# A change to a kernel

A Trainium2 kernel in raw Bass. Each change is traced through the code before it is run; then its result is given, and at the end why.

## The inputs

From the reference program:

~~~python
D_MODEL = 1024
BATCH = 1
SEQ = 512
DEPTH = 2
N_MEM = 256
A_HEADS = 8
A_HEAD_DIM = 64
A_WIDTH = A_HEADS * A_HEAD_DIM
KV_RANK = 128
IDX_HEADS = 8
IDX_DIM = 32
TOPK_MAX = 256
Q_BLOCK = 128
POOL_WINDOWS = (2, 4, 8, 16)
N_POOL_GROUPS = 4
POOL_GROUP = 64
POOL_WIDTH = N_POOL_GROUPS * POOL_GROUP
C_HEADS = 4
C_HEAD_DIM = 64
C_WIDTH = C_HEADS * C_HEAD_DIM
N_BRANCH = 3
REL_BUCKETS = 32
REL_MAX_DIST = 128
D_FF = 2816
EPS = 1e-6
NEG = -1e30
IN_SPLITS = (A_WIDTH, KV_RANK, IDX_HEADS * IDX_DIM, IDX_DIM, IDX_HEADS,
             POOL_WIDTH, C_WIDTH, N_BRANCH * D_MODEL)
IN_WIDTH = sum(IN_SPLITS)
kernel_name = "hybrid_dsa_pool_memattn_macaron"
_drawn_inputs = setup_inputs
def setup_inputs(seed: int = 0) -> dict:
    key = jax.random.key(seed)
    ks = jax.random.split(key, 24)
    f32 = jnp.float32
    L = DEPTH
    def nrm(k, shape, fan_in):
        return jax.random.normal(k, shape, f32) * fan_in ** -0.5
    def gain(k, shape):
        return 1.0 + 0.05 * jax.random.normal(k, shape, f32)
    return {
        "x": jax.random.normal(ks[0], (BATCH, SEQ, D_MODEL), f32),
        "mem": jax.random.normal(ks[1], (BATCH, N_MEM, D_MODEL), f32),
        "rel_bias": 0.5 * jax.random.normal(ks[2], (REL_BUCKETS, A_HEADS), f32),
        "ffn1_norm": gain(ks[3], (L, D_MODEL)),
        "ffn1_w_in": nrm(ks[4], (L, D_MODEL, 2 * D_FF), D_MODEL),
        "ffn1_w_out": nrm(ks[5], (L, D_FF, D_MODEL), D_FF),
        "mix_norm": gain(ks[6], (L, D_MODEL)),
        "w_in": nrm(ks[7], (L, D_MODEL, IN_WIDTH), D_MODEL),
        "kv_norm": gain(ks[8], (L, KV_RANK)),
        "w_uk": nrm(ks[9], (L, KV_RANK, A_HEADS, A_HEAD_DIM), KV_RANK),
        "w_uv": nrm(ks[10], (L, KV_RANK, A_HEADS, A_HEAD_DIM), KV_RANK),
        "w_pool": nrm(ks[11], (L, N_POOL_GROUPS, POOL_GROUP, POOL_GROUP), POOL_GROUP),
        "pool_scale": gain(ks[12], (L, POOL_WIDTH)),
        "mem_norm": gain(ks[13], (L, D_MODEL)),
        "w_mem_kv": nrm(ks[14], (L, D_MODEL, 2 * C_WIDTH), D_MODEL),
        "w_branch_a": nrm(ks[15], (L, A_WIDTH, D_MODEL), A_WIDTH),
        "w_branch_b": nrm(ks[16], (L, POOL_WIDTH, D_MODEL), POOL_WIDTH),
        "w_branch_c": nrm(ks[17], (L, C_WIDTH, D_MODEL), C_WIDTH),
        "w_out": nrm(ks[18], (L, D_MODEL, D_MODEL), D_MODEL),
        "ffn2_norm": gain(ks[19], (L, D_MODEL)),
        "ffn2_w_in": nrm(ks[20], (L, D_MODEL, 2 * D_FF), D_MODEL),
        "ffn2_w_out": nrm(ks[21], (L, D_FF, D_MODEL), D_FF),
        "final_norm": gain(ks[22], (D_MODEL,)),
    }
def setup_inputs(seed=0):
    import zlib
    import numpy as np
    out = dict(_drawn_inputs(seed))
    spreads = {}
    factors = {'kv_norm': 4.947, 'mem_norm': 8.0}
    for name, (base, spread) in spreads.items():
        noise = np.random.default_rng([zlib.crc32(name.encode()), seed]).standard_normal(out[name].shape)
        drawn = base * np.exp(spread * noise) if base else spread * noise
        out[name] = __import__('jax').numpy.asarray(drawn.astype(out[name].dtype))
    for name, factor in factors.items():
        out[name] = (out[name] * factor).astype(out[name].dtype)
    return out
~~~

## The kernel

This version passes the check below. Parts that the changes do not touch are left out, as marked.

~~~python
import math
from contextlib import ExitStack
import numpy as np
import concourse.bass as bass
from concourse import mybir
F32 = mybir.dt.float32
F32R = mybir.dt.float32r
ALU = mybir.AluOpType
ACT = mybir.ActivationFunctionType
AX = mybir.AxisListType
P = 128
D = 1024
T = 512
L = 2
M = 256
KD = D // P
QB = T // P
H = 8
# ... lines 19 to 26 left out
BUCKETS = 32
# ... lines 28 to 32 left out
WMAX = max(WINDOWS)
# ... lines 34 to 51 left out
def attention_steps():
    s = [("C", qb, hp) for qb in range(QB) for hp in range(2)] + [("B", 0, 0), ("B", 1, 0)]
    s += [("Q", 0, 0), ("Q", 0, 1)]
    late = None
    for qb in range(QB):
        a = [("A", qb, h) for h in range(H)]
        if late:
            a.insert(2, late)
        at = a.index(("A", qb, 3))
        if qb + 1 < QB:
            a.insert(at + 1, ("Q", qb + 1, 0))
            a.append(("Q", qb + 1, 1))
        at = a.index(("A", qb, 3))
        a.insert(at + 4, ("U", qb, 0))
        late = ("U", qb, 1)
        s += a
    return s + [("N", 0, 0)] * 3 + [late]
STEPS = attention_steps()
SOFTMAX = [i for i, s in enumerate(STEPS) if s[0] in "AC"]
N_SOFT = len(SOFTMAX)
# ... lines 72 to 77 stand in the diff
    slots = [("in", i) for i in range(N_IN)]
    for f in range(KD):
        slots += [("in", N_IN + 2 * f), ("in", N_IN + 2 * f + 1), ("bc", f)]
    plan, at, scored = {}, 0, 0
    per_slot = N_SCORES // len(SCORE_SLOTS)
    for s in slots:
        scores, steps = [], []
        if s[0] == "in" and s[1] in SCORE_SLOTS:
            scores = list(range(scored, scored + per_slot))
            scored += per_slot
        if s[0] == "bc" or s[1] >= FIRST_STEPS:
            n = 2 if s[0] == "in" else 1
            steps = list(range(at, min(at + n, len(STEPS))))
            at += len(steps)
        picks = 3 if s[0] == "bc" or s[1] >= SCORE_SLOTS.start + IH // per_slot else 0
        plan[s] = (scores, steps, picks)
    assert scored == N_SCORES
    return slots, plan, [list(range(i, min(i + 2, len(STEPS)))) for i in range(at, len(STEPS), 2)] + [[]]
SLOTS, PLAN, TAIL = slot_plan()
def head(n):
    return 2 * (n % 4) + n // 4
def bucket_of(n):
    exact = BUCKETS // 2
    nf = np.maximum(n, 1).astype(np.float32)
    large = exact + (np.log(nf / np.float32(exact)) / np.float32(math.log(MAXDIST / exact))
                     * np.float32(BUCKETS - exact)).astype(np.int32)
    return np.where(n < exact, n, np.minimum(large, BUCKETS - 1))
def constants():
# ... lines 106 to 109 left out
    for g, w in enumerate(WINDOWS):
        rows = slice(64 * (g % 2), 64 * (g % 2) + 64)
        first = 1.0 / np.minimum(np.arange(1, WMAX + 1), w)
        c[rows, K_COUNT + WMAX * (g // 2):K_COUNT + WMAX * (g // 2) + WMAX] = first
    buckets = bucket_of(np.maximum(255 - np.arange(NBIAS), 0))
    hot = (np.arange(BUCKETS)[:, None] == buckets[None, :]).astype(np.float32)
    return c, hot
def trunk(nc, xT, memT, wA, wB0, wB1, wM, wR, par, const, hot, rel, out, bias_rows):
    ctx = ExitStack()
    with ctx:
        def sb(name, shape, dt=F32, scope=ctx):
            return scope.enter_context(nc.sbuf_tensor(name, shape, dt))
        def sem(name):
            return ctx.enter_context(nc.semaphore(name))
        h = sb("h", [P, KD, T])
        u1H, u1L = sb("u1H", [P, KD, T], F32R), sb("u1L", [P, KD, T], F32R)
# ... lines 126 to 128 left out
        near_bias = sb("near_bias", [P, H, 2 * P])
        far_bias = sb("far_bias", [P, H])
# ... lines 131 to 149 left out
        with ExitStack() as mix:
# ... lines 151 to 159 left out
            qlat = sb("qlat", [P, H, P], F32, mix)
# ... lines 161 to 183 left out
        rel_sb = q[0:BUCKETS, 1, 0:H]
        bias_table = q[0:H, 2, 0:NBIAS]
        def masks(qb):
            return causal if qb == 0 else picks[qb][:, :]
        def gain(at, k):
            return pr[:, bass.ds(at + k, 1)]
        bank = [ctx.enter_context(nc.psum_tensor(f"bank{i}", [P, 512], F32)) for i in range(BANKS)]
        sbank = [ctx.enter_context(nc.psum_tensor(f"sbank{i}", [P, 512], F32)) for i in range(2)]
# ... lines 192 to 201 left out
        unit_used = sem("unit_used")
        evacuated = sem("evacuated")
        sigmoid_ready = sem("sigmoid_ready")
        gated = sem("gated")
        hidden_high = sem("hidden_high")
        hidden_ready = sem("hidden_ready")
        u_high = sem("u_high")
        squared = sem("squared")
        u_ready = sem("u_ready")
        ssq_added = sem("ssq_added")
        norm_sum = sem("norm_sum")
        norm_var = sem("norm_var")
        norm_root = sem("norm_root")
        bias_full = sem("bias_full")
# ... lines 216 to 221 stand in the diff
        mem_high = sem("mem_high")
        mem_ready = sem("mem_ready")
        ik_ready = sem("ik_ready")
        iw_full = sem("iw_full")
        iw_ready = sem("iw_ready")
        ckv_squared = sem("ckv_squared")
        ckv_ready = sem("ckv_ready")
        c_full = sem("c_full")
        c_ready = sem("c_ready")
        s_full = sem("s_full")
        relu_ready = sem("relu_ready")
        score_added = sem("score_added")
        pooled = sem("pooled")
# ... lines 235 to 270 left out
                self.eng, self.s, self.n = eng, s, 0
            def done(self, ins):
                self.n += 1
                ins.then_inc(self.s, 1)
            def wait(self):
                self.eng.wait_ge(self.s, self.n)
            def restart(self):
                if self.n:
                    self.wait()
                self.eng.sem_clear(self.s)
                self.n = 0
        block = ctx.enter_context(nc.Block())
        @block.sync
        def _(sp):
# ... lines 285 to 292 stand in the diff
                        for s in range(RAW_SLOTS):
                            sp.wait_ge(split_done, l * UNITS + j * RAW_SLOTS + (unit + s + 1))
                            n = l * per_layer + j * RAW_SLOTS + (first + s)
                            sp.dma_start(raw[:, s, 0:cols],
                                         src[bass.ds(n, 1), :, :].rearrange("a p n -> p (a n)")
                                         ).then_inc(raw_landed[s], 16)
                def ffn_units(f, unit):
                    units(wA, 88, 44 * f, 24, 1024, unit)
                    if f == 0:
                        sp.dma_start(pr[:, :], par[bass.ds(l, 1), :, :].rearrange("a p n -> p (a n)")
                                     ).then_inc(par_loaded, 16)
                        sp.dma_start(mem[:, :, :], memT).then_inc(mem_loaded, 16)
                    units(wB0, 32, 16 * f, 16, 768, unit + 24)
                    units(wA, 88, 44 * f + 24, 20, 1024, unit + 40)
# ... lines 307 to 309 left out
                with sp.Fori(0, 2) as j:
                    for i in range(12):
                        f, kind = i // 3, i % 3
                        s = (U_GBC + i) % RAW_SLOTS
                        sp.wait_ge(split_done, l * UNITS + j * 12 + (U_GBC + i + 1))
                        if kind < 2:
                            src = wM[bass.ds(l * 48 + j * 8 + (24 + 2 * f + kind), 1), :, :]
                        else:
                            src = wR[bass.ds(l * 16 + j * 4 + f, 1), :, :]
                        sp.dma_start(raw[:, s, 0:1024 if kind < 2 else 512],
# ... lines 320 to 323 left out
            for i in range(4):
                sp.wait_ge(out_ready, 2 * i + 2)
                sp.dma_start(out[:, 2 * i:2 * i + 2, :], gate_a[:, 2 * i:2 * i + 2, :]).then_inc(out_stored[i], 16)
            for i in range(4):
                sp.wait_ge(out_stored[i], 16)
        @block.gpsimd
        def _(pool):
            for _s in range(RAW_SLOTS):
                pool.sem_inc(split_done, 1)
            def split(l, group, unit, slot, cols):
                w = slot % SPLIT_SLOTS
                pool.wait_ge(raw_landed[slot], (l * (UNITS // RAW_SLOTS) + group) * 16 + 16)
                apart(pool, (unit_used, unit + 1))
# ... lines 337 to 341 left out
            with pool.Fori(0, L) as l:
                def units(first, count, cols):
                    with pool.Fori(0, count // RAW_SLOTS) as j:
                        for s in range(RAW_SLOTS):
                            split(l, j + first // RAW_SLOTS, l * UNITS + j * RAW_SLOTS + (first + s), s, cols)
                def ffn_units(first):
                    units(first, 24, 1024)
                    units(first + 24, 16, 768)
                    units(first + 40, 20, 1024)
                    units(first + 60, 16, 640)
                ffn_units(0)
                units(U_MEM, 24, 1024)
                with pool.Fori(0, 2) as j:
                    for i in range(12):
                        split(l, j * 3 + (U_GBC + i) // RAW_SLOTS, l * UNITS + j * 12 + (U_GBC + i),
                              (U_GBC + i) % RAW_SLOTS, 1024 if i % 3 < 2 else 512)
                units(U_BA, KD, 512)
                units(U_WO, KD, 1024)
                ffn_units(U_FFN2)
        @block.tensor
        def _(pe):
            for _s in range(SPLIT_SLOTS):
                pe.sem_inc(unit_used, 1)
            pe.sem_inc(norm_var, 1)
            def take_unit(unit):
# ... lines 367 to 373 stand in the diff
                    a, b = wH[:, w, t * P:(t + 1) * P], wL[:, w, t * P:(t + 1) * P]
# ... lines 375 to 380 stand in the diff
                pe.matmul(obank[:, 0:cols], ones, src, start=True, stop=True).then_inc(norm_sum, 1)
            pe.wait_ge(const_loaded, 16)
            pe.wait_ge(rel_loaded, 32)
            pe.matmul(sbank[0][0:H, 0:NBIAS], rel_sb, q[0:BUCKETS, 0, 0:NBIAS], start=True, stop=True
                      ).then_inc(bias_full, 1)
            with pe.Fori(0, L) as l:
                def ffn(unit, chunk, u_from, hid_from, ssq_count, norm_n):
                    def hidden(j, u, c, first):
                        for i in range(4):
                            n, m = l * UNITS + j * 4 + (u + i), l * CHUNKS + j * 4 + (c + i)
                            take_unit(n)
                            free_bank(m)
                            ready = None
                            if first and i == 0:
                                def ready(k):
                                    pe.wait_ge(u_ready, l * 24 + (u_from + k + 1))
                            exact(bank[i][:, :], i % 2, [(k, k) for k in range(KD)], u0H, u0L,
                                  before=ready).then_inc(unit_used, 1)
                            if first and i == 0:
                                pe.wait_ge(ssq_added, l * 24 + ssq_count)
                                sum_rows(ssq[:, :], l * 5 + norm_n)
                    def outs(u, c, n_hid, hid):
                        half = n_hid // 2
                        with pe.Fori(0, 2) as j:
                            for i in range(4):
                                free_bank(l * CHUNKS + j * 4 + (c + i))
                                for part_ in range(2):
                                    take_unit(l * UNITS + j * 8 + (u + 2 * i + part_))
                                    tiles = [(t, t + half * part_) for t in range(half)]
                                    ready = None
                                    if i == 0:
                                        def ready(k):
                                            pe.wait_ge(hidden_ready, l * 44 + (hid + k + 1))
                                    exact(bank[i][:, :], part_, tiles, hidH, hidL, first=part_ == 0,
                                          last=part_ == 1, before=ready).then_inc(unit_used, 1)
# ... lines 416 to 426 left out
                for i in range(4):
# ... lines 428 to 438 left out
                    else:
                        if i == 2:
                            free_bank(l * CHUNKS + (C_MEM + 3))
                        for mb in range(2):
                            rows = slice(mb * P, (mb + 1) * P)
                            for t in range(4):
                                k = 4 * (i - 2) + t
                                a, b = wH[:, w, t * M:(t + 1) * M], wL[:, w, t * M:(t + 1) * M]
                                dst = bank[2 + mb][:, 0:M]
                                pe.matmul(dst, mem_hi[:, k, rows], a, start=k == 0, stop=False)
                                pe.matmul(dst, mem_hi[:, k, rows], b, start=False, stop=False)
                                mm = pe.matmul(dst, mem_lo[:, k, rows], a, start=False, stop=k == KD - 1)
                    mm.then_inc(unit_used, 1)
# ... lines 452 to 454 left out
                def s_bank_free(use):
# ... lines 456 to 461 left out
                    step, at = STEPS[i][0], KIND_INDEX[i] + 1
                    return n % 2, {"A": lambda: (logits_read, l * 32 + at),
                                   "C": lambda: (exp_done, l * N_SOFT + (SOFTMAX.index(i) + 1)),
                                   "Q": lambda: (qlat_ready, l * 8 + at),
                                   "U": lambda: (ya_ready, l * 8 + at),
                                   "B": lambda: (yb_ready, l * 2 + at)}[step]()
                def score(s):
# ... lines 469 to 476 left out
                    dst = sbank[n]
                    pe.matmul(dst[:, 0:width], iq[g, hd // 4, qb * P:(qb + 1) * P], ik[g, 0:width],
                              start=True, stop=True).then_inc(s_full, 1)
                def logits(i):
                    kind, a, b = STEPS[i]
# ... lines 482 to 486 left out
                    dst = sbank[n]
                    if kind == "C":
# ... lines 489 to 491 left out
                        for j in range(2):
                            mm = pe.matmul(dst[:, j * M:(j + 1) * M], qc[rows, j, a * P:(a + 1) * P],
                                           kc[rows, j, :], start=True, stop=True)
                    elif kind == "B":
                        apart(pe, free, (pooled, l * 4 + 4))
                        for j in range(2):
                            rows = slice(64 * j, 64 * j + 64)
                            mm = pe.matmul(dst[rows, :], pr[rows, W_POOL + 64 * a:W_POOL + 64 * a + 64],
                                           (za, zb)[j][rows, a, :], start=True, stop=True)
                    elif kind == "Q":
                        rows = slice(64 * b, 64 * b + 64)
                        for j in range(4):
                            mm = pe.matmul(dst[:, j * P:(j + 1) * P], pr[rows, W_UK + P * j:W_UK + P * (j + 1)],
                                           q[rows, j, a * P:(a + 1) * P], start=True, stop=True)
                    elif kind == "A":
                        pe.wait_ge(qlat_ready, l * 8 + (2 * a + b // 4 + 1))
                        width = P * (a + 1)
                        mm = pe.matmul(dst[:, 0:width], qlat[:, b, :], ckv[:, 0:width], start=True, stop=True)
                    elif kind == "U":
                        pe.wait_ge(olat_ready, l * 8 + (2 * a + b + 1))
                        for j in range(4):
                            hd = head(4 * b + j)
                            mm = pe.matmul(dst[64 * b:64 * b + 64, j * P:(j + 1) * P],
# ... lines 515 to 517 left out
                def turn(i):
                    kind, a, b = STEPS[i]
                    m = SOFTMAX.index(i)
                    pe.wait_ge(probs_ready, l * N_SOFT + (m + 1))
                    if m:
                        pe.wait_ge(pt_ready, l * N_SOFT + m)
                    else:
                        pe.wait_ge(c_ready, l + 1)
                    n = 4 if kind == "C" else a + 1
                    for kb in range(n):
                        mm = pe.transpose(tbank[:, kb * P:(kb + 1) * P],
                                          probs[:, m % 3, kb * P:(kb + 1) * P], ident)
                    mm.then_inc(t_full, 1)
                def values(i):
                    kind, a, b = STEPS[i]
                    m = SOFTMAX.index(i)
                    pe.wait_ge(pt_ready, l * N_SOFT + (m + 1))
                    if kind == "C":
                        if m:
                            pe.wait_ge(yc_ready, l * 8 + m)
                        for j in range(2):
                            for mb in range(2):
                                mm = pe.matmul(obank[64 * b:64 * b + 64, j * P:(j + 1) * P],
                                               vc[:, mb, (2 * j + b) * HD:(2 * j + b + 1) * HD],
                                               pt[:, m % 2, (2 * j + mb) * P:(2 * j + mb + 1) * P],
                                               start=mb == 0, stop=mb == 1)
                    else:
                        if b % 4 == 0:
                            g = 2 * a + b // 4
                            if g:
                                pe.wait_ge(olat_ready, l * 8 + g)
                            else:
                                pe.wait_ge(yc_ready, l * 8 + 8)
                        region = slice((b % 4) * P, (b % 4) * P + P)
                        for kb in range(a + 1):
# ... lines 553 to 566 stand in the diff
                    kind, i = at
                    if kind == "in":
                        off = i if i < N_IN else N_IN + 3 * ((i - N_IN) // 2) + (i - N_IN) % 2
                        cof = i if i < N_IN else N_IN + 4 * ((i - N_IN) // 2) + (i - N_IN) % 2
                        take_unit(l * UNITS + (U_IN + off))
                        free_bank(l * CHUNKS + (C_IN + cof))
                        ready = None
                        if i == 0:
# ... lines 575 to 582 stand in the diff
                        free_bank(l * CHUNKS + (c + 1))
                        if i == 0:
                            pe.wait_ge(yb_ready, l * 2 + 2)
                            pe.wait_ge(yc_ready, l * 8 + 8)
                        exact(bank[c % BANKS][:, :], w, [(0, 4), (1, 5)], yH, yL)
                        exact(bank[(c + 1) % BANKS][:, :], w, [(2, 6), (3, 7)], yH, yL).then_inc(unit_used, 1)
                    scores, steps, _ = PLAN[at]
                    if at == ("in", 2):
                        apart(pe, (ik_ready, l * 5 + 5))
                        for qb in range(QB):
                            mm = pe.transpose(tbank[:, qb * IH:(qb + 1) * IH], iwT[:, qb * P:(qb + 1) * P],
                                              cst[0:8, K_ID:K_ID + 8])
                        mm.then_inc(iw_full, 1)
                        pe.wait_ge(ckv_squared, l + 1)
                        sum_rows(ckv_sq, l * 5 + 4)
                    if at == ("in", 5):
                        pe.wait_ge(ckv_ready, l + 1)
                        pe.wait_ge(iw_ready, l + 1)
                        for kb in range(QB):
                            mm = pe.transpose(tbank[:, kb * P:(kb + 1) * P], ckv[:, kb * P:(kb + 1) * P], ident)
                        mm.then_inc(c_full, 1)
# ... lines 604 to 614 stand in the diff
                    if f == 0:
                        pe.wait_ge(ya_ready, l * 8 + 8)
                    exact(bank[(C_BA + f) % BANKS][:, :], (U_BA + f) % 2, [(k, k) for k in range(4)],
                          yH, yL).then_inc(unit_used, 1)
                for f in range(KD):
                    take_unit(l * UNITS + (U_WO + f))
                    free_bank(l * CHUNKS + (C_WO + f))
                    ready = None
                    if f == 0:
                        def ready(k):
                            pe.wait_ge(merged_ready, l * KD + (k + 1))
                    exact(bank[(C_WO + f) % BANKS][:, :], (U_WO + f) % 2, [(k, k) for k in range(KD)],
                          u1H, u1L, before=ready).then_inc(unit_used, 1)
                ffn(U_FFN2, C_FFN2, 16, sum(HALF), 24, 5)
# ... lines 629 to 631 left out
        def _(act):
            own = Steps(act, scalar_step)
            def root(n, dst, src):
                act.wait_ge(norm_var, n + 1)
                act.activation(dst, src, ACT.Sqrt).then_inc(norm_root, 1)
            def produce(l, k, n, g, hi):
                act.activation(hi[:, k, :], h[:, k, :], ACT.Copy, scale=g).then_inc(u_high, 1)
                act.wait_ge(ssq_added, n)
                act.activation(sq[:, :], h[:, k, :], ACT.Square).then_inc(squared, 1)
            for i in range(4):
                act.dma_start(h[:, 2 * i:2 * i + 2, :], xT[:, 2 * i:2 * i + 2, :]).then_inc(x_loaded[i], 16)
            act.wait_ge(const_loaded, 16)
            for k in range(KD):
                if k % 2 == 0:
                    act.wait_ge(x_loaded[k // 2], 16)
                act.activation(u0H[:, k, :], h[:, k, :], ACT.Copy,
                               scale=cst[:, K_GAIN + k:K_GAIN + k + 1]).then_inc(u_high, 1)
# ... lines 649 to 654 stand in the diff
            act.dma_start(bias_rows, bass.AP(tensor=bias_table.tensor, offset=bias_table.offset,
                                             ap=[bias_table.ap[0], [0, P], [1, NBIAS]])).then_inc(bias_stored, 16)
            act.wait_ge(bias_stored, 16)
            act.dma_start(near_bias[:, :, :], bass.AP(tensor=bias_rows.tensor, offset=P - 1,
                                                      ap=[[NBIAS - 1, P], [P * NBIAS, H], [1, 2 * P]])
                          ).then_inc(bias_loaded, 16)
            with act.Fori(0, L) as l:
                def ffn(chunk, hid_from, root_n, hi, g, n_from):
                    def hidden(j, c, hid):
                        for i in range(2):
                            act.wait_ge(evacuated, chunk_at(l, c + 2 * i) + j * 4)
                            act.activation(sg[:, 0, :], ta[:, :], ACT.Sigmoid).then_inc(sigmoid_ready, 1)
                            apart(act, (gated, l * 44 + j * 2 + (hid + i + 1)))
                            act.activation(hidH[:, bass.ds(j * 2 + i, 1), :].rearrange("p a t -> p (a t)"),
# ... lines 669 to 681 left out
                def last_half(chunk, n_from, g, hi):
                    with act.Fori(0, KD) as k:
                        apart(act, (evacuated, chunk_at(l, chunk + 52) + k))
                        kk = bass.ds(k, 1)
                        row = lambda t: t[:, kk, :].rearrange("p a t -> p (a t)")
                        act.activation(row(hi), row(h), ACT.Copy, scale=gain(g, k)).then_inc(u_high, 1)
                        apart(act, (ssq_added, l * 24 + k + n_from))
                        act.activation(sq[:, :], row(h), ACT.Square).then_inc(squared, 1)
                ffn(0, 0, 1, u1H, G_MIX, 8)
# ... lines 691 to 694 left out
                last_half(0, 8, G_MIX, u1H)
                root(l * 5 + 3, tb[:, :], ta[:, :])
                def exps(i):
                    kind, a, b = STEPS[i]
# ... lines 699 to 702 left out
                    if kind == "A":
                        m = SOFTMAX.index(i)
# ... lines 705 to 709 left out
                    elif kind == "C":
                        m = SOFTMAX.index(i)
# ... lines 712 to 733 left out
                def normalise(i):
                    kind, a, b = STEPS[i]
                    m = SOFTMAX.index(i)
                    act.wait_ge(sum_inverted, l * N_SOFT + (m + 1))
                    parts = [(0, P * (a + 1))] if kind == "A" else [(0, M), (M, 2 * M)]
                    for j, (x, y) in enumerate(parts):
# ... lines 740 to 742 left out
                def take_turned(i):
                    kind, a, b = STEPS[i]
                    m = SOFTMAX.index(i)
                    width = 4 * P if kind == "C" else P * (a + 1)
# ... lines 747 to 750 left out
                def take_values(i):
                    kind, a, b = STEPS[i]
                    m = SOFTMAX.index(i)
                    if kind == "C":
                        act.wait_ge(v_full, l * N_SOFT + (m + 1))
                        rows = slice(64 * b, 64 * b + 64)
                        act.activation(yH[rows, 6:8, a * P:(a + 1) * P],
                                       obank[rows, 0:2 * P].rearrange("p (a t) -> p a t", t=P),
                                       ACT.Copy).then_inc(yc_high, 1)
                    elif b % 4 == 3:
                        act.wait_ge(v_full, l * N_SOFT + (m + 1))
                        act.activation(olat, obank[:, :], ACT.Copy).then_inc(olat_ready, 1)
                def group(now, last):
                    last = [i for i in last if i in SOFTMAX]
                    for i in last:
                        take_turned(i)
                    for i in now:
                        exps(i)
                    for i in last:
                        take_values(i)
                    for i in now:
                        if i in SOFTMAX:
                            normalise(i)
                last = []
                for at in SLOTS:
                    kind, i = at
                    scores, steps, _ = PLAN[at]
                    if at == ("in", 0):
                        act.wait_ge(evacuated, chunk_at(l, C_IN))
                        for g in range(4):
                            act.activation(ik[ID * g:ID * g + ID, :], misc[0:ID, :], ACT.Copy).then_inc(ik_ready, 1)
                        act.activation(iwT, misc[ID:ID + IH, :], ACT.Copy).then_inc(ik_ready, 1)
                    if at == ("in", 1):
                        act.wait_ge(evacuated, chunk_at(l, C_IN + 1))
                        act.activation(ckv_sq, ckv[:, :], ACT.Square).then_inc(ckv_squared, 1)
                    if at == ("in", 3):
                        root(l * 5 + 4, tb[:, :], ta[:, :])
                        act.preload_act_table_set("natural_log_exp_and_others")
                    if at == ("in", 5):
# ... lines 790 to 800 left out
                    if steps:
                        group(steps, last)
                        last = steps
# ... lines 804 to 812 left out
                for steps in TAIL:
                    group(steps, last)
                    last = steps
                for f in range(KD):
                    act.activation(gate_a[:, f, :], gate_a[:, f, :], ACT.Sigmoid).then_inc(gate_ready, 1)
                for f in range(KD):
                    act.wait_ge(merged_sum, l * KD + (f + 1))
                    act.activation(u1H[:, f, :], (tb, sg)[0][:, :], ACT.Copy).then_inc(merged_high, 1)
# ... lines 821 to 831 left out
        def _(dve):
# ... lines 833 to 835 left out
            def inverse_rms(n, dst, count, width, v, s):
# ... lines 837 to 840 left out
                own.done(dve.reciprocal(dst, s))
                own.wait()
                own.done(dve.tensor_tensor(s, dst, dst, ALU.mult))
# ... lines 844 to 848 left out
                own.done(dve.tensor_tensor(dst, dst, s, ALU.mult))
# ... lines 850 to 864 left out
            with dve.Fori(0, L) as l:
                def ffn(unit, chunk, hid_from, norm_n):
                    def hidden(j, u, c, hid):
                        for i in range(2):
                            n = l * 44 + j * 2 + (hid + i + 1)
                            dve.wait_ge(unit_used, unit_at(l, u + 2 * i) + j * 4)
                            dve.tensor_tensor(ta[:, :], bank[2 * i][:, :], rms[:, :], ALU.mult).then_inc(evacuated, 1)
                            dve.wait_ge(unit_used, unit_at(l, u + 2 * i + 1) + j * 4)
# ... lines 873 to 880 left out
                            kk = bass.ds(j * 2 + i, 1)
# ... lines 882 to 897 left out
                    with dve.Fori(0, 2) as j:
                        for i in range(4):
                            dve.wait_ge(unit_used, unit_at(l, unit + 24 + 2 * i + 1) + j * 8)
                            row = h[:, bass.ds(j * 4 + i, 1), :].rearrange("p a t -> p (a t)")
# ... lines 902 to 910 left out
                def finish_h(k, ps, c, scale, n, g, hi, lo):
                    row = (lambda t: t[:, k, :]) if isinstance(k, int) else (
                        lambda t: t[:, bass.ds(k, 1), :].rearrange("p a t -> p (a t)"))
# ... lines 914 to 916 left out
                    dve.scalar_tensor_tensor(row(lo), row(h), gain(g, k), row(hi).bitcast(F32),
# ... lines 918 to 921 left out
                def last_half(unit, chunk, n_from, g, hi, lo):
                    own.restart()
                    with dve.Fori(0, 2) as j:
                        for i in range(4):
                            dve.wait_ge(unit_used, unit_at(l, unit + 60 + 2 * i + 1) + j * 8)
                            finish_h(j * 4 + i, bank[i][:, :], chunk_at(l, chunk + 52 + i) + j * 4, 0.5,
                                     l * 24 + j * 4 + (n_from + i + 1), g, hi, lo)
                ffn(0, 0, 0, 1)
                dve.wait_ge(mem_loaded, l * 16 + 16)
                dve.wait_ge(unit_used, unit_at(l, 59))
                for k in range(KD):
                    ins = dve.tensor_tensor(mem[:, k, :], mem[:, k, :], mem_rms[:, :], ALU.mult)
                    if k < KD - 1:
                        own.done(ins)
                    else:
                        ins.then_inc(mem_normed, 1)
                dve.wait_ge(par_loaded, l * 16 + 16)
                for k in range(KD):
                    dve.wait_ge(mem_high, l * KD + (k + 1))
                    dve.scalar_tensor_tensor(mem_lo[:, k, :], mem[:, k, :], pr[:, G_MEM + k:G_MEM + k + 1],
                                             mem_hi[:, k, :].bitcast(F32), ALU.mult, ALU.subtract
                                             ).then_inc(mem_ready, 1)
                last_half(0, 0, 8, G_MIX, u1H, u1L)
                def mem_kv(i):
# ... lines 946 to 952 stand in the diff
                    mem_kv(i)
                rounds_done = [0]
                def pick_round():
                    qb, n = 1 + rounds_done[0] // (TOPK // 8), rounds_done[0] % (TOPK // 8)
                    rounds_done[0] += 1
                    own.done(dve.max(top8[:, :], picks[qb][:, :]))
                    own.wait()
                    own.done(dve.match_replace(picks[qb][:, :], top8[:, :], picks[qb][:, :], PICKED))
                    own.wait()
                    if n == TOPK // 8 - 1:
                        own.done(dve.tensor_scalar(picks[qb][:, :], picks[qb][:, :], PICKED, NEG,
                                                   ALU.not_equal, ALU.mult))
                        own.wait()
                def add_score(s):
# ... lines 967 to 977 left out
                    if hd == IH - 1:
                        dve.wait_ge(score_added, l * N_SCORES + (s + 1))
                        last = picks[qb][:, qb * P:(qb + 1) * P]
                        own.done(dve.tensor_tensor(last, last, causal, ALU.add))
                        own.wait()
                def window_means():
                    dve.wait_ge(evacuated, chunk_at(l, C_IN + 11))
                    def widen(dst, src, by):
                        own.done(dve.tensor_tensor(dst[:, :, by:T], src[:, :, by:T], src[:, :, 0:T - by], ALU.add))
                        own.done(dve.tensor_copy(dst[:, :, 0:by], src[:, :, 0:by]))
# ... lines 988 to 992 left out
                    for g, w in enumerate(WINDOWS):
# ... lines 994 to 1002 left out
                def logits(i):
                    kind, a, b = STEPS[i]
# ... lines 1005 to 1008 left out
                    if kind == "A":
                        m = SOFTMAX.index(i)
# ... lines 1011 to 1021 left out
                        if near:
                            own.done(ins)
                            dve.scalar_tensor_tensor(p[:, 0:near], src[:, 0:near], far_bias[:, head(b):head(b) + 1],
# ... lines 1025 to 1033 left out
                    elif kind == "C":
                        m = SOFTMAX.index(i)
# ... lines 1036 to 1049 left out
                                                 ).then_inc(yb_ready, 1)
                def invert(i):
                    m = SOFTMAX.index(i)
                    n = 1 if STEPS[i][0] == "A" else 2
                    dve.wait_ge(exp_done, l * N_SOFT + (m + 1))
                    dve.reciprocal(rinv[:, m % 4, 0:n], rsum[:, m % 4, 0:n]).then_inc(sum_inverted, 1)
                def low_values(i):
                    kind, a, b = STEPS[i]
                    m = SOFTMAX.index(i)
                    if kind == "C":
                        dve.wait_ge(yc_high, l * 8 + (m + 1))
                        rows = slice(64 * b, 64 * b + 64)
                        dve.tensor_tensor(yL[rows, 6:8, a * P:(a + 1) * P],
                                          obank[rows, 0:2 * P].rearrange("p (a t) -> p a t", t=P),
                                          yH[rows, 6:8, a * P:(a + 1) * P].bitcast(F32), ALU.subtract
                                          ).then_inc(yc_ready, 1)
                def group(now, last):
                    for i in now:
                        logits(i)
                    for i in last:
                        if i in SOFTMAX:
                            low_values(i)
                    for i in now:
                        if i in SOFTMAX:
                            invert(i)
                last = []
                for at in SLOTS:
                    kind, i = at
                    scores, steps, n_picks = PLAN[at]
                    if kind == "in":
                        off = i if i < N_IN else N_IN + 3 * ((i - N_IN) // 2) + (i - N_IN) % 2
                        cof = i if i < N_IN else N_IN + 4 * ((i - N_IN) // 2) + (i - N_IN) % 2
                        src = bank[(C_IN + cof) % BANKS][:, :]
                        dve.wait_ge(unit_used, unit_at(l, U_IN + off))
                        if i == 0:
                            dve.tensor_tensor(misc[0:40, :], src[0:40, :], rms[0:40, :], ALU.mult
                                              ).then_inc(evacuated, 1)
                        elif 8 <= i < 10:
                            dve.scalar_tensor_tensor(qc[:, i - 8, :], src, HD ** -0.5, rms[:, :], ALU.mult,
                                                     ALU.mult).then_inc(evacuated, 1)
                        else:
                            dst = (ckv[:, :] if i == 1 else iq[:, i - 2, :] if i < 4 else q[:, i - 4, :] if i < 8
                                   else z[:, i - 10, :] if i < 12 else gate_a[:, i - 12, :] if i < N_IN
                                   else gate_bc[:, i % 2, :])
                            dve.tensor_tensor(dst, src, rms[:, :], ALU.mult).then_inc(evacuated, 1)
                    else:
                        dve.wait_ge(unit_used, unit_at(l, U_GBC + 3 * i + 2))
# ... lines 1097 to 1105 left out
                    if at == ("in", 3):
# ... lines 1107 to 1116 left out
                    if steps:
                        group(steps, last)
                        last = steps
                    if at == ("in", 12):
# ... lines 1121 to 1124 left out
                for steps in TAIL:
                    group(steps, last)
                    last = steps
                def merged_low(f):
                    dve.wait_ge(merged_high, l * KD + (f + 1))
                    dve.tensor_tensor(u1L[:, f, :], tb[:, :], u1H[:, f, :].bitcast(F32), ALU.subtract
                                      ).then_inc(merged_ready, 1)
                for f in range(KD):
                    dve.wait_ge(unit_used, unit_at(l, U_BA + f))
# ... lines 1134 to 1146 left out
                for k in range(KD):
                    dve.wait_ge(unit_used, unit_at(l, U_WO + k))
# ... lines 1149 to 1156 left out
def tiles(w):
    k, n = w.shape
    return w.reshape(k // P, P, n // P, P).transpose(2, 1, 0, 3)
def lay_out(i):
# ... lines 1161 to 1164 left out
    for l in range(L):
        for f in ("ffn1", "ffn2"):
            t = flat(tiles(a[f + "_w_in"][l]))
            wA.append(t.reshape(2, FC, P, -1).transpose(1, 0, 2, 3).reshape(2 * FC, P, -1))
            t = tiles(a[f + "_w_out"][l])
            for dst, x, y in ((wB0, 0, HALF[0]), (wB1, HALF[0], FC)):
                half = t[:, :, x:y].reshape(KD, P, 2, -1).transpose(0, 2, 1, 3)
                dst.append(half.reshape(2 * KD, P, -1))
        w = a["w_in"][l]
        at = {"q": 0, "ckv": 512, "iq": 640, "misc": 896, "z": 936, "qc": 1192, "gate": 1448}
        cols = [at["misc"], at["ckv"], at["iq"], at["iq"] + P] + [at["q"] + P * c for c in range(4)]
        cols += [at["qc"], at["qc"] + P, at["z"], at["z"] + P] + [at["gate"] + P * f for f in range(KD)]
        for f in range(KD):
            cols += [at["gate"] + D + P * f, at["gate"] + 2 * D + P * f]
        kv = a["w_mem_kv"][l]
        wM.append(flat(tiles(kv[:, 0:M])))
        wM.append(flat(kv[:, M:].reshape(2, 4, P, M).transpose(0, 2, 1, 3)))
        wM.append(cat([flat(tiles(w[:, c:c + P])) for c in cols]))
        wM.append(flat(tiles(a["w_out"][l])))
        wR.append(flat(cat([tiles(a["w_branch_b"][l]), tiles(a["w_branch_c"][l])], axis=2)))
        wR.append(flat(tiles(a["w_branch_a"][l])))
        after = a["ffn1_norm"][l + 1] if l + 1 < L else a["final_norm"]
# ... lines 1187 to 1195 left out
    arrays = {"xT": token(a["x"]), "memT": token(a["mem"]), "wA": cat(wA), "wB0": cat(wB0), "wB1": cat(wB1),
              "wM": cat(wM), "wR": cat(wR), "par": cat(par), "const": const, "hot": hot, "rel": a["rel_bias"]}
    return {n: np.ascontiguousarray(v) for n, v in arrays.items()}
def kernel(**inputs):
# ... lines 1200 to 1205 left out
    bias_rows = nc.dram_tensor("bias_rows", (H, P, NBIAS), F32, kind="Internal").ap()
# ... lines 1207 to 1209 left out
~~~

## The check

Each version is built for the chip and then run in the instruction-level simulator with its race detector on. The run must end, and the outputs must be finite and agree with the reference within bounds. A version can fail by a data race, a semaphore race, a deadlock, NaN or inf, wrong values, a read of memory that it has not written, or a refusal by the build. The simulator fills memory that was never written with NaN and refuses most reads of bytes that still belong to an earlier tile. The race detector takes semaphore waits and drains, with what follows from them, as order. Queue order serves between TensorE's matmuls and transposes, except in the row-tile case below; on another engine it does not order a compute instruction's write after an earlier compute instruction's read, whatever the distance. It also counts as data races, when nothing orders them, two engines on one PSUM bank and 32-partition quadrant, reads included; two matmuls from different row tiles of one tiling mode into one bank and quadrant; and two Pool instructions in which different Q7 cores both read or both write the same 16 partitions, the cores being counted from each operand's start partition. A wait on an engine's compute instruction covers its earlier compute instructions. Most reads of SBUF or PSUM bytes last written under another tensor's name are refused, padding included.

## Change 1, to the kernel above

~~~diff
--- before.py
+++ after.py
@@ -72,6 +72,7 @@
 KIND_INDEX = [sum(1 for t in STEPS[:i] if t[0] == s[0]) for i, s in enumerate(STEPS)]
 SCORE_SLOTS = range(4, 10)
 FIRST_STEPS = 10
+TURN_AFTER = (4, 6)
 S_USES = [("score", s) for s in range(N_SCORES)] + [("step", i) for i, s in enumerate(STEPS) if s[0] != "N"]
 S_INDEX = {u: n for n, u in enumerate(S_USES)}
 def slot_plan():
@@ -216,6 +217,7 @@
         bias_copied = sem("bias_copied")
         bias_stored = sem("bias_stored")
         bias_loaded = sem("bias_loaded")
+        far_loaded = sem("far_loaded")
         mem_squared = sem("mem_squared")
         mem_ssq = sem("mem_ssq")
         mem_normed = sem("mem_normed")
@@ -285,8 +287,6 @@
             sp.dma_start(cst[:, :], const).then_inc(const_loaded, 16)
             sp.dma_start(q[0:BUCKETS, 0, 0:NBIAS], hot).then_inc(rel_loaded, 16)
             sp.dma_start(q[0:BUCKETS, 1, 0:H], rel).then_inc(rel_loaded, 16)
-            sp.dma_start(far_bias[:, :], bass.AP(tensor=rel.tensor, offset=(BUCKETS - 1) * H, ap=[[0, P], [1, H]])
-                         ).then_inc(bias_loaded, 16)
             with sp.Fori(0, L) as l:
                 def units(src, per_layer, first, count, cols, unit):
                     with sp.Fori(0, count // RAW_SLOTS) as j:
@@ -367,7 +367,7 @@
                 pe.wait_ge(split_done, unit + 1 + RAW_SLOTS)
             def free_bank(chunk):
                 pe.wait_ge(evacuated, chunk + 1)
-            def exact(dst, w, tiles, hi, lo, first=True, last=True, before=None):
+            def exact(dst, w, tiles, hi, lo, first=True, last=True, before=None, between=()):
                 for i, (t, k) in enumerate(tiles):
                     if before:
                         before(k)
@@ -375,6 +375,9 @@
                     pe.matmul(dst, a, hi[:, k, :], start=first and i == 0, stop=False)
                     pe.matmul(dst, b, hi[:, k, :], start=False, stop=False)
                     mm = pe.matmul(dst, a, lo[:, k, :], start=False, stop=last and i == len(tiles) - 1)
+                    for at, small in between:
+                        if at == i:
+                            small()
                 return mm
             def sum_rows(src, n, cols=T):
                 pe.wait_ge(norm_var, n)
@@ -553,14 +556,15 @@
                             mm = pe.matmul(obank[:, region], c_tok[:, kb, :],
                                            pt[:, m % 2, kb * P:(kb + 1) * P], start=kb == 0, stop=kb == a)
                     mm.then_inc(v_full, 1)
-                def group(now, last):
-                    last = [i for i in last if i in SOFTMAX]
+                def group(now, last, turned=0):
                     for j in range(2):
+                        if j < turned:
+                            values(last[j])
                         if j < len(now):
                             logits(now[j])
-                        if j < len(last):
+                        if turned <= j < len(last):
                             turn(last[j])
-                    for i in last:
+                    for i in last[turned:]:
                         values(i)
                 last = []
                 for at in SLOTS:
@@ -575,8 +579,12 @@
                             def ready(k):
                                 pe.wait_ge(u_ready, l * 24 + (8 + k + 1))
                         exact(bank[(C_IN + cof) % BANKS][:, :], (U_IN + off) % 2,
-                              [(k, k) for k in range(KD)], u1H, u1L, before=ready).then_inc(unit_used, 1)
+                              [(k, k) for k in range(KD)], u1H, u1L, before=ready, between=[
+                                  (TURN_AFTER[j], lambda m=m: turn(m)) for j, m in enumerate(last)]
+                              ).then_inc(unit_used, 1)
+                        turned = len(last)
                     else:
+                        turned = 0
                         take_unit(l * UNITS + (U_GBC + 3 * i + 2))
                         w = (U_GBC + 3 * i + 2) % 2
                         c = C_GBC + 4 * i + 2
@@ -604,11 +612,11 @@
                     for s in scores:
                         score(s)
                     if steps:
-                        group(steps, last)
-                        last = steps
+                        group(steps, last, turned)
+                        last = [i for i in steps if i in SOFTMAX]
                 for steps in TAIL:
                     group(steps, last)
-                    last = steps
+                    last = [i for i in steps if i in SOFTMAX]
                 for f in range(KD):
                     take_unit(l * UNITS + (U_BA + f))
                     free_bank(l * CHUNKS + (C_BA + f))
@@ -649,6 +657,8 @@
                 if k:
                     act.wait_ge(ssq_added, k)
                 act.activation(sq[:, :], h[:, k, :], ACT.Square).then_inc(squared, 1)
+            act.dma_start(far_bias[:, :], bass.AP(tensor=rel.tensor, offset=(BUCKETS - 1) * H,
+                                                  ap=[[0, P], [1, H]])).then_inc(far_loaded, 16)
             act.wait_ge(bias_full, 1)
             act.activation(bias_table, sbank[0][0:H, 0:NBIAS], ACT.Copy).then_inc(bias_copied, 1)
             act.wait_ge(bias_copied, 1)
@@ -946,7 +956,8 @@
                     dve.wait_ge(unit_used, unit_at(l, U_MEM + (i if i < 2 else 3)))
                     dst = kc[:, i, :] if i < 2 else vc[:, i - 2, :]
                     dve.tensor_copy(dst, bank[i][:, 0:M]).then_inc(evacuated, 1)
-                dve.wait_ge(bias_loaded, 32)
+                dve.wait_ge(bias_loaded, 16)
+                dve.wait_ge(far_loaded, 16)
                 mem_kv(0)
                 inverse_rms(l * 5 + 3, rms[:, :], D, T, ta, tb)
                 for i in range(1, 4):
~~~

### Trace

1. Diff hunks in order.
 - H1 adds the Python constant `TURN_AFTER = (4, 6)`.
 - H2 adds semaphore `far_loaded`.
 - H3 removes the SP DMA into `far_bias` that raised `bias_loaded` by 16.
 - H4 and H5 give `exact` a `between` list, called after the three matmuls of tile index `at`.
 - H6 rewrites PE `group`: for each j it issues `values(last[j])` if j < turned, then `logits(now[j])`, then `turn(last[j])` if not yet turned. The remaining values follow. It touches `obank`, `sbank`, `tbank`, `pt`, `v_full`, `s_full` and `t_full`.
 - H7 makes "in" slots issue the turns inside `exact`, with `turned = len(last)`; "bc" slots set 0.
 - H8 passes `turned` and filters `last` to softmax steps.
 - H9 adds the `far_bias` DMA on the ACT queue, raising `far_loaded`.
 - H10 replaces the DVE wait `bias_loaded, 32` with `bias_loaded, 16` and `far_loaded, 16`.

2. Far bias, H2, H3, H9, H10. Is each semaphore total still reachable? `bias_loaded` is now raised only by the `near_bias` DMA, to 16. `far_loaded` is raised once, to 16. Both DMAs are outside the layer loop, and neither semaphore is cleared in printed lines. The Trainium skill on DMA says only the full 16 means all data has landed, and that two in-flight DMAs sharing one semaphore are a hazard; here each DMA has its own. The source `rel` is an input, and the destination `far_bias` is written only here. DVE reads it in `logits`, after both waits. The ACT reads, if any, are in lines left out. The visible part closes on `dve.wait_ge(far_loaded, 16)`.

3. Transposes inside an accumulation, H4, H5, H7. Do they disturb the open group? `exact` accumulates in `bank[(C_IN + cof) % BANKS]`, while `turn` writes `tbank`, under another name. The PSUM page limits a `first_mm` clear to the bank containing the output. If `tbank` were carved from one of the `bank` tensors, that would matter; its declaration is among lines left out. Nothing printed shows an overlap. TensorE matmuls start and complete in program order, so the later tiles add as before. Tiles number KD = 8, so indices 4 and 6 exist. The lambda binds `m=m`, so each call gets its own step index. `last` has at most two entries, matching `TURN_AFTER`.

4. First use of the plan. `PLAN[("in",10)]` has i = 10 ≥ FIRST_STEPS, so n = 2 and steps = [0, 1], which are C(0,0) and C(0,1). `last` is empty, so PE runs logits(0), logits(1) and sets last = [0, 1]. `PLAN[("in",11)]` has steps = [2, 3], C(1,0) and C(1,1). These four have SOFTMAX indices 0, 1, 2, 3.

5. Turns in slot ("in", 11). PE needs `probs_ready` ≥ 1 for step 0. ACT raises it in `normalise(0)`, in its slot-10 group, after `sum_inverted` from DVE `invert(0)`, also in slot 10. Neither needs slot-11 PE output. turn(0) is issued after tile 4, with c_ready ≥ 1 from the ("in",5) transposes. turn(1) after tile 6 needs `probs_ready` ≥ 2 and `pt_ready` ≥ 1. Could ACT be stuck before `take_turned(0)`? Its slot-11 work has no score, and the printed special cases are for slots 0, 1, 3 and 5. The group begins with `for i in last: take_turned(i)`, so `pt_ready` reaches 1, then 2. DVE waits for this slot's `unit_used`, which comes when the exact ends. The turns progress.

6. PE group in slot ("in",11), with now = [2, 3], last = [0, 1], turned = 2. The issue order is values(0), logits(2), values(1), logits(3). values(0): m = 0, so it waits only `pt_ready` ≥ 1, writes `obank` and raises `v_full` to 1. logits(2): its sbank is freed by the use two back, whose release belongs to slot-10 `exps(0)`, so it is issued.

7. values(1): m = 1. It waits `pt_ready` ≥ 2, then `if m: pe.wait_ge(yc_ready, l * 8 + m)`, that is `yc_ready` ≥ 1 in layer 0. Who raises it? DVE `low_values(0)`, which first runs `dve.wait_ge(yc_high, l * 8 + (m + 1))`, with value 1. ACT raises `yc_high` only in `take_values(0)`.

8. Where is `take_values(0)` on ACT? The group order is take_turned(0), take_turned(1), exps(2), exps(3), take_values(0), take_values(1). So exps(3) must pass first. It exponentiates the logits of step 3, and `exp_done` is what releases a C step's sbank. Its waits are in lines left out, so could it go ahead before logits(3) has run? The data it needs are written by PE in logits(3), and any correct wait, on `s_full` directly or through DVE, needs that matmul. A version without such a wait would have raced before this change. PE has logits(3) queued behind values(1).

9. The cycle, in numbers: PE stands at `yc_ready` ≥ 1 with logits(3) behind it; ACT stands in exps(3) for those logits, with take_values(0) behind it; DVE cannot run low_values(0), since `yc_high` is 0. DVE's own group also puts `for i in now: logits(i)` before `low_values`. No other line raises `yc_ready` or `yc_high`.

10. Did the earlier order have this cycle? There PE ran logits(2), turn(0), logits(3), turn(1), and only then values(0) and values(1). With logits(3) already issued, exps(3) could complete, then take_values(0), low_values(0) and values(1). The new interleave moves values(1) in front of logits(3), while ACT and DVE keep their orders.

11. Remaining places. A values step: `b % 4 == 0` waits on `olat_ready` of an earlier group, a similar hazard met later. In "bc" slots and TAIL, turned = 0, so the old order stays. Filtering `last` in H8 only drops non-softmax entries, as the removed line in `group` did. `pt` has two slots, m % 2, and turned pairs use different ones. The A values steps, the "bc" slots and TAIL are not reached before the cycle.

12. Weighing: the far-bias move looks sound, and the embedded turns can progress. The wait cycle at ("in", 11), layer 0, depends on queue orders alone, so it should occur on every schedule, before any output is written. The forecast is a deadlock.

Verdict before the run: it deadlocks (chance of passing: 3 in 100).

### Result

The version deadlocked.

~~~text
DeadlockException: Deadlock detected!
simulate(): machine quiescent with 34 timeline(s) still parked — deadlock:
  core 0 I-1113: parked on SemWait { wait: SyncWait { sync_type: semaphore, id: 114, ant_name: Some("unit_used"), wait_mode: sem_ge_reg, wait_value: None, wait_reg: Some("Pool_tmp_1109") }, receive_overhead_ns: 35 }
  core 0 I-3136: parked on SemWait { wait: SyncWait { sync_type: semaphore, id: 159, ant_name: Some("yc_ready"), wait_mode: sem_ge_reg, wait_value: None, wait_reg: Some("PE_tmp_2482") }, receive_overhead_ns: 29 }
  core 0 I-6397: parked on SemWait { wait: SyncWait { sync_type: semaphore, id: 151, ant_name: Some("logit_max"), wait_mode: sem_ge_reg, wait_value: None, wait_reg: Some("Activation_tmp_6394") }, receive_overhead_ns: 4 }
[cut]
~~~

## Trying a fix

Steps 7 to 9 found it: `PE_tmp_2482` on `yc_ready` is `values(1)`, holding back `logits(3)`. `Activation_tmp_6394` on `logit_max` is the wait likely inside `exps(3)`; Pool's `unit_used` follows. The message is cut. The second `values` must follow both `logits`.

~~~diff
--- before.py
+++ after.py
@@ -559,5 +559,5 @@
                 def group(now, last, turned=0):
                     for j in range(2):
-                        if j < turned:
+                        if j < min(turned, 1):
                             values(last[j])
                         if j < len(now):
@@ -565,5 +565,5 @@
                         if turned <= j < len(last):
                             turn(last[j])
-                    for i in last[turned:]:
+                    for i in last[min(turned, 1):]:
                         values(i)
                 last = []
~~~

PE now issues `values(0)`, `logits(2)`, `logits(3)`, `values(1)`, so ACT can pass `exps(3)` and reach `take_values(0)`. Each first `values` waits only on `yc_ready` or `olat_ready` from an earlier group, and no pair joins head 3 to head 4 or head 7 to the next head 0. Every values step still runs once. The remaining risk is a left-out wait that the turns inside `exact` upset, or `far_bias` being read elsewhere; both look unlikely. Chance of passing: 87 in 100.

The patched version passed the check.

The pass confirms that this PE order removes the deadlock; it was not run on a chip. The patch cures the fault and gives up only issuing the second `values` between the two `logits`. The cause's "must follow" holds only while ACT and DVE keep their orders, and only where the second `values` is a C step. In an A pair the second `values` has `b % 4` other than 0 and waits only on `pt_ready`, so there the patch orders more than this fault needs. The forecast's "waits only on" is false: `values` also has `pe.wait_ge(pt_ready, l * N_SOFT + (m + 1))`, met by `take_turned`. The placing of `logit_max` in `exps(3)` was a marked guess at left-out lines.

## Why change 1 failed

The rule comes from the code: an engine stopped at a `wait_ge` cannot issue the increment queued behind it, nor the work that another engine needs in order to reach its own increment. Before the change, PE issued both `logits` of a group ahead of either `values`, which protected these lines.

A chip would hang too: the Trainium skill's "Debugging Trainium Hangs" lists unsatisfiable semaphore waits as a cause, and its TensorE page lets only LDWEIGHTS move ahead. Not run on a chip.

The trace in hindsight. The forecast was right, and by the real cause. Steps 7 to 9 decided it, and they hold. Recounted, the numbers hold too: steps [0, 1] in slot 10, [2, 3] in slot 11, ten hunks.

Step 8 rested on left-out lines for what `exps(3)` waits on; the message shows ACT on `logit_max`, which fits. Steps 2 and 3 left open ACT reads of `far_bias` and where `tbank` lies. The deadlock does not settle these, but the patched version keeps both pieces of code and is clean in the check. Step 11's "similar hazard met later", on `olat_ready`, is false. In the printed plan a step with `b % 4 == 0` is always the first entry of the filtered `last`. The `take_values` that its `olat_ready` wait needs stands in an earlier ACT group, whose `logits` PE has already issued.

To carry over. When work for a previous step is moved ahead of new work on one engine's queue, take each wait in the moved work and walk the producer's queue on the other engines. If the producer sits behind work that needs the item now delayed, the orders form a cycle.
